# A change to a kernel

A Trainium2 kernel in raw Bass. Each change is traced through the code before it is run; then its result is given, and at the end why.

## The inputs

From the reference program:

~~~python
D_MODEL = 1024
BATCH = 1
SEQ = 128
DEPTH = 2
DEC_BATCH = 1
DEC_SEQ = 128
PAST_LEN = 128
GRID_W = 64
N_EVEN = (DEPTH + 1) // 2
N_ODD = DEPTH // 2
HEAD_DIM = 64
NAT_HEADS = 8
NAT_WIN_H = 8
NAT_WIN_W = 16
DIFF_HEADS = 4
NAT_WIDTH = NAT_HEADS * HEAD_DIM
DIFF_WIDTH = DIFF_HEADS * 2 * HEAD_DIM
EVEN_IN = 3 * NAT_WIDTH + 3 * DIFF_WIDTH
EVEN_OUT = NAT_WIDTH + DIFF_WIDTH
ROPE_THETA = 10000.0
Q_BLOCK = 128
DN_HEADS = 8
DN_DK = 128
DN_DV = 128
DN_QK_WIDTH = DN_HEADS * DN_DK
DN_WIDTH = DN_HEADS * DN_DV
DN_CONV_CH = 2 * DN_QK_WIDTH + DN_WIDTH
DN_CONV = 3
DN_CHUNK = 64
ODD_IN = DN_CONV_CH + 4 * DN_HEADS + DN_WIDTH
N_EXPERTS = 16
N_GROUPS = 4
EXPERTS_PER_GROUP = N_EXPERTS // N_GROUPS
TOP_K = 2
EXPERT_FF = 512
ALPHA = (2 * DEPTH) ** 0.25
BETA = (8 * DEPTH) ** -0.25
EPS = 1e-5
kernel_name = 'nat_diffattn_deltanet_moe_diffusion_step'
F32 = jnp.float32
~~~

The reference program's inputs, by name, type and shape:

~~~text
x_prompt: float32 [1, 128, 1024]
x_sample: float32 [1, 128, 1024]
cache_nat_k: float32 [1, 1, 128, 8, 64]
cache_nat_v: float32 [1, 1, 128, 8, 64]
cache_diff_k: float32 [1, 1, 128, 4, 2, 64]
cache_diff_v: float32 [1, 1, 128, 4, 128]
state_delta: float32 [1, 1, 2, 8, 128, 128]
c: float32 [1, 1024]
c_ctx: float32 [1024]
w_in_even: float32 [1, 1024, 3072]
w_out_even: float32 [1, 1024, 1024]
nat_bias: float32 [1, 8, 15, 31]
diff_lam: float32 [1, 4, 64]
diff_subln: float32 [1, 128]
w_in_odd: float32 [1, 1024, 4128]
conv_odd: float32 [1, 3, 3072]
a_log_odd: float32 [1, 2, 8]
dt_bias_odd: float32 [1, 2, 8]
onorm_odd: float32 [1, 128]
w_out_odd: float32 [1, 1024, 1024]
ada_w: float32 [2, 1024, 6144]
ada_b: float32 [2, 6144]
ln_g: float32 [2, 2, 1024]
ln_b: float32 [2, 2, 1024]
router_w: float32 [1024, 16]
router_b: float32 [16]
moe_wg: float32 [2, 16, 1024, 512]
moe_wu: float32 [2, 16, 1024, 512]
moe_wd: float32 [2, 16, 512, 1024]
~~~

## The kernel

This version passes the check below. Parts that the changes do not touch are left out, as marked.

~~~python
from contextlib import ExitStack
import math
import concourse.bass as bass
from concourse import mybir
P = 128
D = 1024
KC = D // P
T = 256
SLOT = 4096
RING = 6
DEPTH = 2
N_EXP = 16
# ... lines 13 to 20 stand in the diff
LEVELS = 7
# ... lines 22 to 28 left out
for _n, _w in (("ident", 128), ("mean", 128), ("le", 128), ("gt", 128), ("ge", 128), ("lt", 128),
# ... lines 30 to 32 left out
N_CONST = _at
# ... lines 34 to 36 left out
for _n, _w in (("cond", KC * 2), ("ada_b", 192), ("ln_g", 4 * 16), ("ln_b", 4 * 16), ("router", KC * 16),
               ("router_b", 16), ("subln", 1), ("onorm", 1), ("conv", 24 * 3), ("a_log", 16),
               ("dt_bias", 16), ("w_ab", KC * 32)):
# ... lines 40 to 42 left out
def build_program(nc, slots, x_t, consts, even_consts, params, nat_kc, nat_vc, diff_kc, diff_vc, nat_bias, lam_in, state0,
                  y_out, nk_out, nv_out, dk_out, dv_out, st_out):
    ctx = ExitStack()
    with ctx:
        def sb(name, shape):
            return ctx.enter_context(nc.sbuf_tensor(name, shape, F32))
        ring = sb("ring", [P, RING, SLOT])
        res = sb("res", [P, KC, T])
        act_t = sb("act_t", [P, KC, T])
        cst = sb("cst", [P, N_CONST])
        par = sb("par", [P, N_PARAM])
        mod = sb("mod", [P, 192])
# ... lines 55 to 61 stand in the diff
            return cst[:, a:b]
# ... lines 63 to 68 left out
        ident = c_("ident")
        sems = {}
        def S(name):
            if name not in sems:
                sems[name] = ctx.enter_context(nc.semaphore(name))
            return sems[name]
        slot_full = [S(f"slot_full{k}") for k in range(RING)]
        slot_free = [S(f"slot_free{k}") for k in range(RING)]
        mod_v = mod[:, :].rearrange("p (l j c s) -> p l j c s", l=DEPTH, j=6, c=KC)
# ... lines 78 to 85 left out
        cond_t = take(16)
# ... lines 87 to 107 left out
        o_ss = take(16)
# ... lines 109 to 114 stand in the diff
                a_at[0] = 0
            a_at[0] += n
            assert a_at[0] <= 17408, a_at[0]
# ... lines 118 to 162 left out
        for w, f in zip(sets, free_q):
# ... lines 164 to 166 left out
        s0 = act_t[:, :, :].rearrange("p c n -> p (c n)").rearrange("p (d h n) -> p d h n", d=2, h=HEADS)
        def bcast(ap, n):
            return ap.unsqueeze(2).to_broadcast([ap.shape[0], ap.shape[1], n])
        block = ctx.enter_context(nc.Block())
        class Chain:
            def __init__(self, eng, name):
                self.eng, self.sem, self.n, self.off = eng, S(name), 0, None
            def link(self, ins):
                ins.then_inc(self.sem, 1)
                self.n += 1
                self.eng.wait_ge(self.sem, self.n if self.off is None else self.off + self.n)
            def enter(self, i, per):
# ... lines 179 to 184 stand in the diff
                self.n = self.mark + times * self.per
        meet_n = {}
        def meet(eng, name):
            meet_n[name] = meet_n.get(name, 0) + 1
            eng.drain().then_inc(S("phase_done"), 1)
            eng.wait_ge(S("phase_done"), 4 * meet_n[name])
        def at_ring(n0, off=0):
            return (n0 + off) % RING, (n0 + off) // RING
        def wait_slot(eng, n0, off=0, turns=None):
            k, t = at_ring(n0, off)
            if turns is None:
                eng.wait_ge(slot_full[k], 16 * (t + 1))
# ... lines 197 to 221 stand in the diff
            sl = slice(site * 16, site * 16 + 16)
            shift, scale = (mod_v[:, l, j + i].rearrange("p c s -> p (c s)") for i in range(2))
            ch.link(dve.tensor_scalar(scale, scale, 1.0, None, ALU.add))
            ch.link(dve.tensor_tensor(mod_g[:, sl], p_("ln_g")[:, sl], scale, ALU.mult))
            ch.link(dve.tensor_tensor(mod_b[:, sl], p_("ln_b")[:, sl], scale, ALU.mult))
            ch.link(dve.tensor_tensor(mod_b[:, sl], mod_b[:, sl], shift, ALU.add))
        def ln_pe(pe, site):
            for half, (name, src) in enumerate((("ln_mean", res), ("ln_var", act_t))):
                if half == 1:
                    pe.wait_ge(S("ln_sq"), site + 1)
                for c in range(KC):
                    last = pe.matmul(bank[6 + half][:, 0:T], c_("mean"), src[:, c, :], start=(c == 0), stop=(c == KC - 1))
                last.then_inc(S(name), 1)
        def ln_act(act, ch, site):
            act.wait_ge(S("ln_centred"), site + 1)
            act.activation(act_t[:, :, :], res[:, :, :], ACT.Square).then_inc(S("ln_sq"), 1)
# ... lines 238 to 240 left out
            act.activation(t, t, ACT.Exp, scale=-0.5).then_inc(S("ln_rstd"), 1)
        def ln_dve(dve, ch, site):
            dve.wait_ge(S("ln_mean"), site + 1)
            mean = bank[6][:, 0:T].unsqueeze(1).to_broadcast([P, KC, T])
            dve.tensor_tensor(res[:, :, :], res[:, :, :], mean, ALU.subtract).then_inc(S("ln_centred"), 1)
# ... lines 246 to 274 left out
        def second_round(eng, i, n, layer, body, skipped=None):
# ... lines 276 to 281 left out
        def first_slot(eng, i, n, most=2 * T):
# ... lines 283 to 287 left out
        def moe_pe(pe, layer, n0):
# ... lines 289 to 322 left out
            def gate_up_products(n, par, window, wait):
                for m in range(2):
                    k = (n0 + 3 * n + m) % RING
                    if wait:
                        wait_slot(pe, n0, 3 * n + m, wait[0])
# ... lines 328 to 341 left out
            def gate_up(i, n):
                at = first_slot(pe, i, n)
                gate_up_products(n, n % 2, bass.ds(at, P), (i,)).then_inc(S("gu_done"), 1)
                second_round(pe, i, n, L, lambda base: round2(i, n, base))
                pe.wait_ge(S("round2"), nth(i, n) * N_R2 + (N_R2 + 16 * N_R2 * L))
            def round2(i, n, base):
                at = first_slot(pe, i, n, 2 * T - CAP)
                if not (i is None and n == 0):
                    pe.wait_ge(S("he_ready"), nth(i, n) + 16 * L)
                gate_up_products(n, 1 - n % 2, bass.ds(at + CAP, P), None).then_inc(S("round2"), 1)
                wait_slot(pe, n0, 3 * n + 2, i)
# ... lines 353 to 357 left out
            def down(i, n):
                wait_slot(pe, n0, 3 * n + 2, i)
# ... lines 360 to 387 left out
        def moe_act(act, ch, layer, n0):
            L = layer
            act.wait_ge(S("logits"), L + 1)
            act.activation(scores, bank[0][:, 0:32], ACT.Exp, scale=-1.0).then_inc(S("sig_exp"), 1)
            for n in range(4):
                s, q = n // 2, n % 2
                act.wait_ge(S("htok_done"), 4 * L + n + 1)
                act.activation(h_tok[:, s, q * 512:(q + 1) * 512], bank[2 + n][:, :], ACT.Copy).then_inc(S("htok_copied"), 1)
            for c in range(KC):
                act.wait_ge(S("xg_done"), c + 1 + 8 * L)
                act.activation(xg[:, c, 0:512], bank[2 + c % 4][:, :], ACT.Copy).then_inc(S("xg_copied"), 1)
# ... lines 399 to 403 left out
            act.sem_inc(S("y_copied"), 4)
            def silu(i, n):
                act.wait_ge(S("gu_done"), nth(i, n) + (1 + 16 * L))
                act.activation(sg[:, n % 2, :], bank[n % 2][:, :], ACT.Silu).then_inc(S("silu_done"), 1)
                def body(base):
                    act.wait_ge(S("round2"), base + 1)
                    act.activation(sg2, bank[1 - n % 2][:, :], ACT.Silu).then_inc(S("round2"), 1)
                    at = first_slot(act, i, n, 2 * T - CAP)
# ... lines 412 to 417 left out
                for m in range(2):
                    act.sem_inc(slot_free[at_ring(n0, 3 * n + m)[0]], 1)
            def y_copy(i, n):
                at = first_slot(act, i, n)
# ... lines 422 to 427 left out
                act.sem_inc(slot_free[at_ring(n0, 3 * n + 2)[0]], 1)
# ... lines 429 to 441 left out
        def moe_dve(dve, ch, layer, n0):
# ... lines 443 to 524 left out
            def he_product(i, n):
# ... lines 526 to 530 left out
                second_round(dve, i, n, L, body, lambda: dve.sem_inc(S("round2"), N_R2))
# ... lines 532 to 548 left out
        def out_pe(pe, layer, n0):
            for q in range(2):
                k = wait_slot(pe, n0, q)
# ... lines 552 to 559 left out
        def out_dve(dve, ch, layer, n0):
            for q in range(2):
                for b in range(2):
                    dve.wait_ge(S("mix_done"), 4 * layer + 2 * q + b + 1)
                    for o in range(2):
                        for s in range(2):
                            c = 4 * q + 2 * b + o
                            r = res[:, c, s * P:(s + 1) * P]
                            last = dve.scalar_tensor_tensor(r, bank[2 * q + b][:, o * T + s * P:o * T + (s + 1) * P],
                                                            gate_col(layer, 2, c, s), r, ALU.mult, ALU.add)
                dve.sem_inc(slot_free[at_ring(n0, q)[0]], 1)
            ch.link(last)
        BATCHES = [(s, d, hq) for s in range(2) for hq in range(2) for d in range(2)]
        def lev(b2, lv, u):
            return b2 * 2 * (LEVELS - 1) + 2 * (lv - 1) + u + 1
        def delta_pe(pe):
            def tr(i):
# ... lines 577 to 579 left out
                for s in range(2):
# ... lines 581 to 587 stand in the diff
                for c in range(KC):
                    last = pe.matmul(bank[i % 3][:, 0:T], w[:, c, (i % 4) * P:(i % 4 + 1) * P], act_t[:, c, :],
                                     start=(c == 0), stop=(c == KC - 1))
# ... lines 591 to 612 stand in the diff
                last = pe.matmul(bank[7][:, i * 16:i * 16 + 16], c_(m), gv[:, :, d, :], start=True, stop=True)
# ... lines 614 to 616 left out
            for n in range(8):
# ... lines 618 to 620 left out
                for j in range(4):
                    h = 4 * hq + j
                    last = pe.transpose(bank[n % 4][:, j * P:(j + 1) * P],
                                        dqkv[:, s, w * 1024 + h * P:w * 1024 + (h + 1) * P], ident)
# ... lines 625 to 627 left out
            for b2 in range(4):
# ... lines 629 to 643 left out
                for u in range(2):
                    b = 2 * b2 + u
                    w = sets[u]
                    pe.wait_ge(S("xt0_ready"), b + 1)
                    for j in range(4):
# ... lines 649 to 659 stand in the diff
                        if lv == 1:
                            pe.wait_ge(S("x0_copied"), 2 * b2 + u + 1)
                        else:
                            pe.wait_ge(S("x_summed"), lev(b2, lv - 1, u))
# ... lines 664 to 667 left out
                    for u in range(2):
                        w = sets[u]
                        pe.wait_ge(S("ly_copied"), lev(b2, lv, u))
                        if lv == 1:
                            pe.wait_ge(S("at_ready"), 2 * b2 + u + 1)
# ... lines 673 to 680 left out
                for u in range(2):
# ... lines 682 to 684 left out
                    if s == 1:
                        pe.wait_ge(S("s0_in"), 16)
                        pe.wait_ge(S("x_summed"), lev(b2, LEVELS - 2, u))
# ... lines 688 to 721 left out
            for s in range(2):
                pe.wait_ge(S("do_ready"), s + 1)
                for q in range(2):
                    for j in range(4):
                        c = 4 * q + j
                        last = pe.transpose(bank[2 * s + q][:, j * P:(j + 1) * P],
                                            o_d[:, s, c * P:(c + 1) * P], ident)
# ... lines 729 to 731 left out
            out_pe(pe, 1, OOUT0)
        def delta_act(act, ch):
            ab = ab_raw.rearrange("p (s n) -> p s n", s=2)
            for i in range(24):
# ... lines 736 to 739 left out
                    act.wait_ge(S("conv_sum"), i - 2)
# ... lines 741 to 747 stand in the diff
            act.wait_ge(S("conv_sum"), 24)
            act.activation(conv_o[:, 23 % 3], conv_o[:, 23 % 3], ACT.Silu).then_inc(S("conv_done"), 1)
            for q in range(2):
                for s in range(2):
# ... lines 752 to 758 stand in the diff
            act.activation(beta.rearrange("p (s n) -> p s n", s=2), ab[:, :, 16:32], ACT.Exp, scale=-1.0)\
# ... lines 760 to 763 left out
            act.activation(qk_ss, qk_ss, ACT.Exp, scale=-0.5).then_inc(S("qk_rs"), 1)
# ... lines 765 to 767 left out
            for i, (dst, d) in enumerate(((ev, 0), (ev, 1), (kv, 0), (kv, 1))):
# ... lines 769 to 771 left out
            for n in range(8):
                w, s, hq = n // 4, (n // 2) % 2, n % 2
                act.wait_ge(S("qkt_done"), n + 1)
                act.activation(qk_t[:, w, s, 4 * hq:4 * hq + 4, :], bank[n % 4][:, :].rearrange("p (h n) -> p h n", h=4),
                               ACT.Copy).then_inc(S("qkt_copied"), 1)
            for b2 in range(4):
                for u in range(2):
                    b = 2 * b2 + u
# ... lines 780 to 783 left out
                for u in range(2):
                    b = 2 * b2 + u
                    w = sets[u]
                    act.wait_ge(S("x0_done"), b + 1)
# ... lines 788 to 796 stand in the diff
                        act.activation(w["Y"], bank[3 * u][:, :].rearrange("p (h n) -> p h n", h=4), ACT.Copy)\
                           .then_inc(S("ly_copied"), 1)
                for u in range(2):
                    b = 2 * b2 + u
                    s, d, hq = BATCHES[b]
                    if s == 0:
# ... lines 803 to 805 left out
                        act.activation(st_stage[:, u], bank[3 * u + 1][:, :].rearrange("p (h n) -> p h n", h=4), ACT.Copy)\
# ... lines 807 to 809 left out
            act.activation(o_ss, o_ss, ACT.Exp, scale=-0.5).then_inc(S("o_rs"), 1)
            for s in range(2):
                for q in range(2):
                    act.wait_ge(S("dot_done"), 2 * s + q + 1)
                    act.activation(act_t[:, 4 * q:4 * q + 4, s * P:(s + 1) * P],
                                   bank[2 * s + q][:, :].rearrange("p (h n) -> p h n", h=4), ACT.Copy,
                                   scale=p_("onorm")).then_inc(S("dot_copied"), 1)
            act.wait_ge(S("dot_copied"), 4)
            act.sem_inc(S("dot_banks_free"), 1)
        def delta_pool(pool, ch):
# ... lines 820 to 833 left out
            for b2 in range(4):
# ... lines 835 to 850 left out
                for lv in range(LEVELS):
                    for u in range(2):
# ... lines 853 to 855 left out
                        if lv == 0:
                            pool.wait_ge(S("lt_ready"), b + 1)
                            ch.link(pool.tensor_tensor(w["XT"], w["LT"], mask4(lvl[:, d, 0]), ALU.mult))
                            pool.tensor_tensor(w["XT"], w["XT"], mask4(ident), ALU.add).then_inc(S("xt0_ready"), 1)
                        else:
                            if lv >= 2:
                                pool.wait_ge(S("ly_done"), lev(b2, lv - 1, u))
                            pool.tensor_tensor(w["LM"], w["LT"], mask4(lvl[:, d, lv]), ALU.mult).then_inc(S("lm_ready"), 1)
# ... lines 864 to 875 left out
        def delta_dve(dve, ch):
# ... lines 877 to 882 left out
            for i in range(24):
# ... lines 884 to 888 left out
                ch.link(dve.scalar_tensor_tensor(y, z[:, :, 1:129], cw[:, i, 1:2], y, ALU.mult, ALU.add))
# ... lines 890 to 897 stand in the diff
            ch.link(dve.tensor_tensor(xv, ab[:, :, 0:16], p_("dt_bias").unsqueeze(1).to_broadcast([P, 2, 16]), ALU.add))
# ... lines 899 to 906 left out
                              negA.unsqueeze(1).to_broadcast([P, 2, 16]), ALU.mult).then_inc(S("g_ready"), 1)
# ... lines 908 to 913 stand in the diff
                ch.link(dve.tensor_tensor(dsq, qk, qk, ALU.mult))
# ... lines 915 to 928 left out
            for b2 in range(4):
                for u in range(2):
                    b = 2 * b2 + u
# ... lines 932 to 936 left out
                    dve.tensor_tensor(w["AT"], w["DT"], ps(3 * u + 2), ALU.mult).then_inc(S("at_ready"), 1)
# ... lines 938 to 945 stand in the diff
                        if lv < LEVELS - 1:
                            ch.link(dve.tensor_tensor(w["X"], w["X"], ps(3 * u + 2), ALU.add))
                        dve.tensor_tensor(w["XT"], w["XT"], ps(3 * u + 1), ALU.add).then_inc(S("x_summed"), 1)
                        dve.wait_ge(S("x_summed"), lev(b2, lv, u))
                for u in range(2):
                    b = 2 * b2 + u
                    s, d, hq = BATCHES[b]
                    w = sets[u]
                    if s == 1:
# ... lines 955 to 958 left out
                        oo = o_d[:, s, 512 * hq:512 * hq + 512].rearrange("p (h n) -> p h n", h=4)
# ... lines 960 to 964 left out
                    dve.sem_inc(S("xt_final"), 1)
                for u in range(2):
                    b = 2 * b2 + u
# ... lines 968 to 971 left out
                for u in range(2):
                    b = 2 * b2 + u
# ... lines 974 to 976 left out
                    oo = o_d[:, s, 512 * hq:512 * hq + 512].rearrange("p (h n) -> p h n", h=4)
# ... lines 978 to 981 left out
# ... lines 982 to 988 stand in the diff
# ... lines 989 to 991 left out
            for s in range(2):
                oo = o_d[:, s, :].rearrange("p (h n) -> p h n", h=8)
                ch.link(dve.tensor_tensor(oo, oo, bcast(o_ss[:, s * 8:s * 8 + 8], P), ALU.mult))
                dve.tensor_tensor(o_d[:, s, :], o_d[:, s, :], dgate[:, s, :], ALU.mult).then_inc(S("do_ready"), 1)
            out_dve(dve, ch, 1, OOUT0)
        PAIRS = [(kind, s, c) for kind in range(2) for s in range(2) for c in range(4)]
        @block.tensor
# ... lines 999 to 1012 stand in the diff
                for c in range(KC):
# ... lines 1014 to 1019 stand in the diff
                col = (0, 512, 1536, 2048)[wi]
                if n >= 2:
                    pe.wait_ge(S("ht_copied"), n - 1)
                for j in range(4):
                    last = pe.transpose(bank[4 + n % 2][:, j * P:(j + 1) * P], qkv[:, s, col + j * P:col + (j + 1) * P], ident)
                last.then_inc(S("ht_done"), 1)
            pe.wait_ge(S("ht_copied"), 8)
            pe.wait_ge(S("even_in"), 112)
            def sc(p):
                kind, s, c = PAIRS[p]
                if p >= 2:
                    pe.wait_ge(S("exp_done"), 2 * (p - 1))
                for j in range(2):
                    bk = bank[p % 2 + 6 * j]
# ... lines 1034 to 1036 left out
                    last = pe.matmul(bk[:, 0:P], q, heads_t[r, 2 * kind + 1, s, c, :], start=True, stop=not biased_)
                    if biased_:
                        last = pe.matmul(bk[:, 0:P], ident, bias[:, 2 * c + j, :], start=False, stop=True)
                    if s == 1:
                        cache = nkc if kind == 0 else dkc
                        last = pe.matmul(bk[:, P:2 * P], q, cache[r, c, :], start=True, stop=True)
# ... lines 1043 to 1073 left out
                last.then_inc(S("pv_done"), 1)
# ... lines 1075 to 1088 stand in the diff
                if kind == 1:
                    pe.wait_ge(S("o_normed"), 1)
                for j in range(4):
                    last = pe.transpose(bank[g][:, j * P:(j + 1) * P], o_tok[:, s, kind * 512 + j * P:kind * 512 + (j + 1) * P], ident)
                last.then_inc(S("ot_done"), 1)
            pe.wait_ge(S("ot_copied"), 4)
            out_pe(pe, 0, EOUT0)
# ... lines 1096 to 1098 left out
            moe_pe(pe, 0, MOE0)
# ... lines 1100 to 1106 left out
            moe_pe(pe, 1, MOE1)
# ... lines 1108 to 1110 left out
            for s in range(2):
                for q in range(2):
                    for j in range(4):
                        last = pe.transpose(bank[2 * s + q][:, j * P:(j + 1) * P], res[:, 4 * q + j, s * P:(s + 1) * P], ident)
                    last.then_inc(S("yt_done"), 1)
        @block.scalar
        def _(act):
# ... lines 1118 to 1125 stand in the diff
                q, s = n // 2, n % 2
                if q in (3, 4) and s == 1:
                    continue
                act.wait_ge(S("proj_done"), n + 1)
                dst = qkv[:, s, q * 512:(q + 1) * 512]
                act.activation(dst, bank[n % 4][:, :], ACT.Copy, scale=(0.125 if q in (0, 3) else 1.0))\
                   .then_inc(S("proj_act"), 1)
                act.wait_ge(S("proj_act"), 1 + len([m for m in range(n) if not (m // 2 in (3, 4) and m % 2 == 1)]))
# ... lines 1134 to 1140 stand in the diff
                wi, s = n // 2, n % 2
                act.wait_ge(S("ht_done"), n + 1)
                act.activation(heads_t[:, wi, s], bank[4 + n % 2][:, :].rearrange("p (c n) -> p c n", c=4), ACT.Copy)\
                   .then_inc(S("ht_copied"), 1)
            def ptc(p):
# ... lines 1146 to 1150 left out
                act.activation(probs_t[:, p % 2].rearrange("p j n -> p (j n)")[:, 0:n], bank[2 + p % 2][:, 0:n], ACT.Copy)\
                   .then_inc(S("pt_copied"), 1)
            def oc(g):
                kind, s = g // 2, g % 2
                act.wait_ge(S("pv_done"), 4 * g + 4)
                act.activation(o_tok[:, s, kind * 512:(kind + 1) * 512], bank[4][:, :], ACT.Copy)\
                   .then_inc(S("o_copied"), 1)
            for p in range(18):
                if p < 16:
# ... lines 1160 to 1163 left out
                    for j in range(2):
                        act.wait_ge(S("max_done"), 2 * p + j + 1)
# ... lines 1166 to 1173 stand in the diff
                    oc((p - 2) // 4)
            act.wait_ge(S("o_ms"), 1)
            ch.link(act.activation(rms[:, 0:8], rms[:, 0:8], ACT.Ln))
            act.activation(rms[:, 0:8], rms[:, 0:8], ACT.Exp, scale=-0.5).then_inc(S("o_rms"), 1)
            for g in range(2):
                act.wait_ge(S("ot_done"), g + 1)
                act.activation(act_t[:, 0:4, g * P:(g + 1) * P], bank[g][:, :].rearrange("p (c n) -> p c n", c=4), ACT.Copy)\
                   .then_inc(S("ot_copied"), 1)
            for g in range(2):
                act.wait_ge(S("ot_done"), g + 3)
                act.activation(act_t[:, 4:8, g * P:(g + 1) * P], bank[2 + g][:, :].rearrange("p (c n) -> p c n", c=4),
                               ACT.Copy, scale=sub_g).then_inc(S("ot_copied"), 1)
# ... lines 1186 to 1188 left out
            moe_act(act, ch, 0, MOE0)
# ... lines 1190 to 1196 left out
            moe_act(act, ch, 1, MOE1)
# ... lines 1198 to 1200 left out
            for g in range(4):
                s, q = g // 2, g % 2
                act.wait_ge(S("yt_done"), g + 1)
                act.activation(y_tok[:, s, q * 512:(q + 1) * 512], bank[g][:, :], ACT.Copy).then_inc(S("y_ready"), 1)
        @block.vector
# ... lines 1206 to 1214 stand in the diff
                ch.link(dve.tensor_copy(ln_scaled[:, 64 * i + 48:64 * i + 64], p_(name)[:, 48:64]))
            ch.link(dve.tensor_scalar(sub_g, p_("subln"), 1.0 - (0.8 - 0.6 * math.exp(0.0)), None, ALU.mult))
            dve.wait_ge(S("even_in"), 112)
            lamp = lam_p.rearrange("p (a b n) -> p a b n", a=2, b=2)
# ... lines 1219 to 1230 stand in the diff
                t1 = rope_1.rearrange("p (h n) -> p h n", h=8)
# ... lines 1232 to 1241 left out
                if q == 3:
# ... lines 1243 to 1249 stand in the diff
            def mxp(p):
# ... lines 1251 to 1255 left out
                                      AX, ALU.max, negate=True).then_inc(S("max_done"), 1)
# ... lines 1257 to 1264 stand in the diff
                kind, s, c = PAIRS[q]
# ... lines 1266 to 1285 left out
            for s in range(2):
# ... lines 1287 to 1293 stand in the diff
            meet(dve, "dve")
            ln_dve(dve, ch, 0)
            meet(dve, "dve")
            moe_dve(dve, ch, 0, MOE0)
# ... lines 1298 to 1304 left out
            moe_dve(dve, ch, 1, MOE1)
            meet(dve, "dve")
            ln_dve(dve, ch, 3)
            meet(dve, "dve")
# ... lines 1309 to 1317 stand in the diff
                    sp.dma_start(ring[:, k, :], slots[bass.ds(turn * RING + (RING + k), 1)].rearrange("a p n -> (a p) n")).then_inc(slot_full[k], 16)
        @block.gpsimd
        def _(pool):
            ch = Chain(pool, "pool_step")
# ... lines 1322 to 1336 stand in the diff
            meet(pool, "pool")
# ... lines 1338 to 1351 left out
def shape_constants():
# ... lines 1353 to 1357 left out
    lv = []
# ... lines 1359 to 1375 left out
    out["rank16"] = np.broadcast_to(16.0 - np.arange(16), (P, 16))
    return [np.ascontiguousarray(np.concatenate([np.asarray(out[n], f) for n in names], 1)) for names in (CONST_W, EVEN_W)]
def kernel(**inputs):
    import numpy as np
    import concourse.bacc as bacc
    from concourse.bass_utils import run_bass_kernel_spmd as run
    a = {k: np.asarray(v) for k, v in inputs.items()}
    def rows(w, n):
        k, m = w.shape
        return w.reshape(k // P, P, m // n, n).transpose(2, 1, 0, 3).reshape(m // n, P, (k // P) * n)
    def feat(v):
        v = v.reshape(v.shape[:-1] + (-1, P))
        return np.moveaxis(v, -1, 0)
    def moe_slots(l):
        g = np.stack([np.stack([rows(a["moe_wg"][l, e], FF)[0], rows(a["moe_wu"][l, e], FF)[0],
                                rows(a["moe_wd"][l, e], D)[0]]) for e in range(N_EXP)])
# ... lines 1392 to 1400 stand in the diff
        return np.broadcast_to(v.reshape(1, -1), (P, v.size))
    par = {
        "cond": feat(np.stack([a["c_ctx"], a["c"][0]])).transpose(0, 2, 1).reshape(P, -1),
        "ada_b": np.repeat(feat(a["ada_b"]).reshape(P, 96), 2, axis=1),
        "ln_g": np.repeat(feat(a["ln_g"]).reshape(P, 32), 2, axis=1),
        "ln_b": np.repeat(feat(a["ln_b"]).reshape(P, 32), 2, axis=1),
        "router": rows(a["router_w"], 16)[0],
# ... lines 1408 to 1413 left out
        "w_ab": rows(np.ascontiguousarray(w_odd[:, 3072:3104]), 32)[0],
# ... lines 1415 to 1420 left out
    consts, even_consts = shape_constants()
# ... lines 1422 to 1440 left out
~~~

## The check

Each version is built for the chip and then run in the instruction-level simulator with its race detector on. The run must end, and the outputs must be finite and agree with the reference within bounds. A version can fail by a data race, a semaphore race, a deadlock, NaN or inf, wrong values, a read of memory that it has not written, or a refusal by the build. The simulator fills memory that was never written with NaN and refuses most reads of bytes that still belong to an earlier tile.

## Change 1, to the kernel above

~~~diff
--- before.py
+++ after.py
@@ -13,8 +13,11 @@
 FF = 512
 FC = FF // P
 HEADS = 8
-ADA_A, EIN0, ADA_B, EOUT0, MOE0, OIN0, ADA_C, OOUT0, MOE1, N_SLOTS = 0, 4, 10, 22, 24, 72, 80, 88, 90, 138
-SLOTS_FIRST, SLOTS_EVEN, SLOTS_ODD = 4, 12, 8
+EIN0, EOUT0, MOE0, OIN0, OOUT0, MOE1, N_SLOTS = 4, 22, 24, 72, 88, 90, 138
+ADA_SLOTS = (list(range(4)) + [EIN0 + 2 * q + 1 for q in range(6)] + [EIN0 + 12 + q for q in range(6)]
+             + [OIN0 + 2 * q + 1 for q in range(8)])
+POOL_JOBS = (0, 2, 10, 11, 12, 13, 14)
+ADA_FIRST, ADA_PROJ, ADA_EVEN, N_ADA = 4, 10, 16, 24
 CAP = 128
 ALPHA = (2 * DEPTH) ** 0.25
 EPS = 1e-5
@@ -55,7 +58,8 @@
         small = sb("small", [P, 680])
         arena = sb("arena", [P, 17408])
         flags = ctx.enter_context(nc.sbuf_tensor("flags", [P, 2, N_EXP], mybir.dt.int32))
-        ada_row = sb("ada_row", [2, 512])
+        ones = sb("ones", [P, 1])
+        ada_prod = sb("ada_prod", [P, 512])
         bank = [ctx.enter_context(nc.psum_tensor(f"bank{i}", [P, 512], F32)) for i in range(8)]
         def c_(name):
             a, b = CONST_W[name]
@@ -109,6 +113,7 @@
         ab_raw = take(64)
         rstd = arena[:, 0:T]
         o_d = sb("o_delta", [P, 2, 1024])
+        ada_acc = o_d[:, :, :].rearrange("p b (s n) -> p b s n", s=2)
         a_at = [0]
         def ar(n, reset=False):
             if reset:
@@ -179,6 +184,9 @@
                 self.off = i * per
                 self.mark = self.n
                 self.per = per
+            def post(self, ins):
+                ins.then_inc(self.sem, 1)
+                self.n += 1
             def leave(self, times):
                 assert self.n - self.mark == self.per, self.n - self.mark
                 self.off = None
@@ -197,25 +205,51 @@
             else:
                 eng.wait_ge(slot_full[k], turns * 16 + 16 * (t + 1))
             return k
-        def ada_rows(pe, n0, q, job, bk):
-            k = wait_slot(pe, n0, q)
+        def ada_part(eng, ch, streams, job, chunks=range(KC)):
+            k, t = at_ring(ADA_SLOTS[job])
             w = ring[:, k, :].rearrange("p (c n) -> p c n", c=KC)
+            if chunks[0] == 0:
+                eng.wait_ge(slot_full[k], 16 * (t + 1))
+                if job >= 2:
+                    eng.wait_ge(S("ada_sums"), job - 1)
+            for c in chunks:
+                for s in streams:
+                    acc, col = ada_acc[:, job % 2, s, :], cond_t[:, 2 * c + s:2 * c + s + 1]
+                    if c == 0:
+                        ins = eng.tensor_scalar(acc, w[:, c, :], col, None, ALU.mult)
+                    elif eng is nc.gpsimd:
+                        ch.link(eng.tensor_scalar(ada_prod[:, :], w[:, c, :], col, None, ALU.mult))
+                        ins = eng.tensor_tensor(acc, acc, ada_prod[:, :], ALU.add)
+                    else:
+                        ins = eng.scalar_tensor_tensor(acc, w[:, c, :], col, acc, ALU.mult, ALU.add)
+                    if c == KC - 1:
+                        ins.then_inc(S(f"ada_acc{s}"), 1)
+                    elif s == streams[0] and len(streams) == 2:
+                        ch.post(ins)
+                    else:
+                        ch.link(ins)
+            if 1 in streams and chunks[-1] == KC - 1:
+                for s in range(2):
+                    eng.wait_ge(S(f"ada_acc{s}"), job + 1)
+                eng.sem_inc(slot_free[k], 1)
+        def ada_dve(dve, ch, job, chunks=range(KC)):
+            ada_part(dve, ch, (0,) if job in POOL_JOBS else (0, 1), job, chunks)
+        def ada_pool(pool, ch, first, end):
+            for job in range(first, end):
+                if job in POOL_JOBS:
+                    ada_part(pool, ch, (1,), job)
+        def ada_sum(pe, job, bk):
+            for s in range(2):
+                pe.wait_ge(S(f"ada_acc{s}"), job + 1)
             if job >= 1:
                 pe.wait_ge(S("ada_stored"), job)
-            for c in range(KC):
-                last = pe.matmul(bk[0:2, :], cond_t[:, 2 * c:2 * c + 2], w[:, c, :], start=(c == 0), stop=(c == KC - 1))
-            last.then_inc(S("ada_rows"), 1)
-        def ada_columns(pe, job, bk):
-            pe.wait_ge(S("ada_copied"), job + 1)
             for m in range(4):
-                last = pe.transpose(bk[:, 2 * m:2 * m + 2], ada_row[0:2, m * P:(m + 1) * P], ident[0:2, 0:2])
-            last.then_inc(S("ada_columns"), 1)
-        def ada_copy(act, n0, q, job, bk):
-            act.wait_ge(S("ada_rows"), job + 1)
-            act.activation(ada_row[:, :], bk[0:2, :], ACT.Copy).then_inc(S("ada_copied"), 1)
-            act.sem_inc(slot_free[at_ring(n0, q)[0]], 1)
+                for s in range(2):
+                    last = pe.matmul(bk[:, 2 * m + s:2 * m + s + 1], ada_acc[:, job % 2, s, m * P:(m + 1) * P], ones[:, :],
+                                     start=True, stop=True)
+            last.then_inc(S("ada_sums"), 1)
         def ada_store(dve, job, bk):
-            dve.wait_ge(S("ada_columns"), job + 1)
+            dve.wait_ge(S("ada_sums"), job + 1)
             sl = slice(8 * job, 8 * job + 8)
             dve.tensor_tensor(mod[:, sl], bk[:, 0:8], p_("ada_b")[:, sl], ALU.add).then_inc(S("ada_stored"), 1)
         def fold_norm(dve, ch, site, l, j):
@@ -581,7 +615,7 @@
                     last = pe.transpose(bank[4 + i % 2][:, s * P:(s + 1) * P], conv_o[:, i % 3, s, :], ident)
                 last.then_inc(S("tok_done"), 1)
             for i in range(24):
-                k = wait_slot(pe, OIN0, i // 4)
+                k = wait_slot(pe, OIN0, 2 * (i // 4))
                 if i >= 3:
                     pe.wait_ge(S("z_copied"), i - 2)
                 w = ring[:, k, :].rearrange("p (c n) -> p c n", c=KC)
@@ -591,22 +625,26 @@
                 last.then_inc(S("z_done"), 1)
                 if i >= 2:
                     tr(i - 2)
+                if i % 4 == 3 and i >= 7:
+                    ada_sum(pe, ADA_EVEN + i // 4 - 1, bank[6])
             tr(22)
             tr(23)
             pe.wait_ge(S("z_copied"), 24)
             for q in range(2):
-                k = wait_slot(pe, OIN0, 6 + q)
+                k = wait_slot(pe, OIN0, 2 * (6 + q))
                 w = ring[:, k, :].rearrange("p (c n) -> p c n", c=KC)
                 for s in range(2):
                     for c in range(KC):
                         last = pe.matmul(bank[2 * q + s][:, :], act_t[:, c, s * P:(s + 1) * P], w[:, c, :],
                                          start=(c == 0), stop=(c == KC - 1))
                     last.then_inc(S("dg_done"), 1)
+                ada_sum(pe, ADA_EVEN + 5 + q, bank[5])
             for s in range(2):
                 for c in range(KC):
                     last = pe.matmul(bank[6][:, s * 32:s * 32 + 32], act_t[:, c, s * P:(s + 1) * P],
                                      p_("w_ab")[:, c * 32:c * 32 + 32], start=(c == 0), stop=(c == KC - 1))
             last.then_inc(S("ab_done"), 1)
+            ada_sum(pe, N_ADA - 1, bank[5])
             pe.wait_ge(S("g_ready"), 1)
             gv = g_tok.rearrange("p (s d h) -> p s d h", s=2, d=2)
             for i, (m, d) in enumerate((("le", 0), ("ge", 1), ("gt", 0), ("lt", 1))):
@@ -649,11 +687,6 @@
                         last = pe.transpose(bank[3 * u][:, j * P:(j + 1) * P], w["XT"][:, j, :], ident)
                     last.then_inc(S("x0_done"), 1)
                 for lv in range(1, LEVELS):
-                    if lv in (2, 4):
-                        q = 2 * b2 + lv // 2 - 1
-                        ada_rows(pe, ADA_C, q, SLOTS_FIRST + SLOTS_EVEN + q, bank[6])
-                    if lv in (3, 5):
-                        ada_columns(pe, SLOTS_FIRST + SLOTS_EVEN + 2 * b2 + (lv - 1) // 2 - 1, bank[7])
                     for u in range(2):
                         w = sets[u]
                         pe.wait_ge(S("lm_ready"), lev(b2, lv, u))
@@ -741,7 +774,7 @@
                 act.activation(zpad[:, i % 3, :, 1:129], bank[i % 3][:, 0:T].rearrange("p (s n) -> p s n", s=2),
                                ACT.Copy).then_inc(S("z_copied"), 1)
                 if i % 4 == 3:
-                    act.sem_inc(slot_free[at_ring(OIN0, i // 4)[0]], 1)
+                    act.sem_inc(slot_free[at_ring(OIN0, 2 * (i // 4))[0]], 1)
                 if i >= 1:
                     act.wait_ge(S("conv_sum"), i)
                     act.activation(conv_o[:, (i - 1) % 3], conv_o[:, (i - 1) % 3], ACT.Silu).then_inc(S("conv_done"), 1)
@@ -752,7 +785,7 @@
                     act.wait_ge(S("dg_done"), 2 * q + s + 1)
                     act.activation(dgate[:, s, q * 512:(q + 1) * 512], bank[2 * q + s][:, :], ACT.Silu)\
                        .then_inc(S("dg_copied"), 1)
-                act.sem_inc(slot_free[at_ring(OIN0, 6 + q)[0]], 1)
+                act.sem_inc(slot_free[at_ring(OIN0, 2 * (6 + q))[0]], 1)
             act.wait_ge(S("sp_abs"), 1)
             ch.link(act.activation(sp_b, sp_b, ACT.Exp, scale=-1.0))
             act.activation(sp_b, sp_b, ACT.Ln, bias=1.0).then_inc(S("sp_ln"), 1)
@@ -788,9 +821,6 @@
                     act.activation(w["X"], bank[3 * u][:, :].rearrange("p (h n) -> p h n", h=4), ACT.Copy)\
                        .then_inc(S("x0_copied"), 1)
                 for lv in range(1, LEVELS):
-                    if lv in (2, 4):
-                        q = 2 * b2 + lv // 2 - 1
-                        ada_copy(act, ADA_C, q, SLOTS_FIRST + SLOTS_EVEN + q, bank[6])
                     for u in range(2):
                         w = sets[u]
                         act.wait_ge(S("ly_done"), lev(b2, lv, u))
@@ -890,8 +920,15 @@
                 dve.scalar_tensor_tensor(y, z[:, :, 2:130], cw[:, i, 2:3], y, ALU.mult, ALU.add).then_inc(S("conv_sum"), 1)
                 if i >= 3:
                     to_tok(i - 3)
+                ada_dve(dve, ch, ADA_EVEN + i // 4, range(2 * (i % 4), 2 * (i % 4) + 2))
+                if i % 4 == 1 and i >= 9:
+                    ada_store(dve, ADA_EVEN + i // 4 - 2, bank[6])
             for i in range(21, 24):
                 to_tok(i)
+            ada_store(dve, ADA_EVEN + 4, bank[6])
+            for q in range(6, 8):
+                ada_dve(dve, ch, ADA_EVEN + q)
+                ada_store(dve, ADA_EVEN + q - 1, bank[5])
             dve.wait_ge(S("ab_done"), 1)
             ch.link(dve.tensor_copy(ab, bank[6][:, 0:64].rearrange("p (s n) -> p s n", s=2)))
             xv = sp_x.rearrange("p (s n) -> p s n", s=2)
@@ -908,6 +945,7 @@
             ch.link(dve.tensor_scalar(beta, beta, 1.0, None, ALU.add))
             ch.link(dve.reciprocal(beta, beta))
             ch.link(dve.tensor_scalar(nbeta, beta, -1.0, None, ALU.mult))
+            ada_store(dve, N_ADA - 1, bank[5])
             dve.wait_ge(S("tok_copied"), 24)
             for s in range(2):
                 qk = dqkv[:, s, 0:2048]
@@ -938,8 +976,6 @@
                 for u in range(2):
                     dve.wait_ge(S("x0_copied"), 2 * b2 + u + 1)
                 for lv in range(1, LEVELS):
-                    if lv in (3, 5):
-                        ada_store(dve, SLOTS_FIRST + SLOTS_EVEN + 2 * b2 + (lv - 1) // 2 - 1, bank[7])
                     for u in range(2):
                         w = sets[u]
                         dve.wait_ge(S("dx_done"), lev(b2, lv, u))
@@ -982,7 +1018,7 @@
                     if s == 0:
                         dve.wait_ge(S("st_ready"), b + 1)
                     dve.sem_inc(S("batch_end"), 1)
-            dve.wait_ge(S("ada_stored"), SLOTS_FIRST + SLOTS_EVEN + SLOTS_ODD)
+            dve.wait_ge(S("ada_stored"), N_ADA)
             fold_norm(dve, ch, 2, 1, 3)
             for s in range(2):
                 ch.link(dve.tensor_tensor(dsq[:, s * 1024:(s + 1) * 1024], o_d[:, s, :], o_d[:, s, :], ALU.mult))
@@ -999,14 +1035,13 @@
         def _(pe):
             pe.wait_ge(S("params_in"), 16)
             pe.wait_ge(S("consts_in"), 16)
-            pe.wait_ge(S("cond_ready"), 1)
-            for q in range(SLOTS_FIRST):
-                ada_rows(pe, ADA_A, q, q, bank[q % 2])
-                ada_columns(pe, q, bank[2 + q % 2])
+            pe.wait_ge(S("ones_set"), 1)
+            for q in range(ADA_FIRST):
+                ada_sum(pe, q, bank[6])
             meet(pe, "pe")
             for n in range(12):
                 q, s = n // 2, n % 2
-                k = wait_slot(pe, EIN0, q)
+                k = wait_slot(pe, EIN0, 2 * q)
                 w = ring[:, k, :].rearrange("p (c n) -> p c n", c=KC)
                 if n >= 4:
                     pe.wait_ge(S("proj_copied"), n - 3)
@@ -1014,6 +1049,9 @@
                     last = pe.matmul(bank[n % 4][:, :], act_t[:, c, s * P:(s + 1) * P], w[:, c, :],
                                      start=(c == 0), stop=(c == KC - 1))
                 last.then_inc(S("proj_done"), 1)
+                if s == 1 and q >= 1:
+                    ada_sum(pe, ADA_FIRST + q - 1, bank[6])
+            ada_sum(pe, ADA_PROJ - 1, bank[6])
             pe.wait_ge(S("proj_copied"), 12)
             for n in range(8):
                 wi, s = n // 2, n % 2
@@ -1075,14 +1113,12 @@
             for p in range(18):
                 if p < 16:
                     sc(p)
-                if p < SLOTS_EVEN:
-                    ada_rows(pe, ADA_B, p, SLOTS_FIRST + p, bank[5])
                 if 1 <= p < 17:
                     pt(p - 1)
                 if p >= 2:
                     pv(p - 2)
-                if p < SLOTS_EVEN:
-                    ada_columns(pe, SLOTS_FIRST + p, bank[5])
+                if p % 2 == 1 and 3 <= p < 15:
+                    ada_sum(pe, ADA_PROJ + (p - 3) // 2, bank[5])
             for g in range(4):
                 kind, s = g // 2, g % 2
                 pe.wait_ge(S("o_copied"), 4)
@@ -1118,8 +1154,8 @@
             ch = Chain(act, "act_step")
             act.wait_ge(S("params_in"), 16)
             act.activation(cond_t, p_("cond"), ACT.Silu).then_inc(S("cond_ready"), 1)
-            for q in range(SLOTS_FIRST):
-                ada_copy(act, ADA_A, q, q, bank[q % 2])
+            act.wait_ge(S("x_in"), 16)
+            act.activation(res[:, :, :], act_t[:, :, :], ACT.Copy, scale=ALPHA).then_inc(S("alpha_x"), 1)
             meet(act, "act")
             act.activation(lam_w[:, 0:2], lam_w[:, 0:2], ACT.Exp).then_inc(S("lam_exp"), 1)
             for n in range(12):
@@ -1134,7 +1170,7 @@
                 act.wait_ge(S("proj_copied"), n) if n else None
                 act.sem_inc(S("proj_copied"), 1)
                 if s == 1:
-                    act.sem_inc(slot_free[at_ring(EIN0, q)[0]], 1)
+                    act.sem_inc(slot_free[at_ring(EIN0, 2 * q)[0]], 1)
                 if s == 0 and q in (1, 2, 4, 5):
                     act.sem_inc(S("kv_out_ready"), 1)
             for n in range(8):
@@ -1166,8 +1202,6 @@
                         act.activation(probs[:, p % 2, j, 0:nk], bank[p % 2 + 6 * j][:, 0:nk], ACT.Exp,
                                        bias=mx[:, 2 * p + j:2 * p + j + 1],
                                        accum_out=sums[:, 2 * p + j:2 * p + j + 1]).then_inc(S("exp_done"), 1)
-                if p < SLOTS_EVEN:
-                    ada_copy(act, ADA_B, p, SLOTS_FIRST + p, bank[5])
                 if 1 <= p < 17:
                     ptc(p - 1)
                 if p >= 2 and (p - 2) % 4 == 3:
@@ -1206,9 +1240,14 @@
         def _(dve):
             ch = Chain(dve, "dve_step")
             dve.wait_ge(S("params_in"), 16)
-            for q in range(SLOTS_FIRST):
-                ada_store(dve, q, bank[2 + q % 2])
-            dve.wait_ge(S("ada_stored"), SLOTS_FIRST)
+            dve.memset(ones[:, :], 1.0).then_inc(S("ones_set"), 1)
+            dve.wait_ge(S("cond_ready"), 1)
+            for q in range(ADA_FIRST):
+                ada_dve(dve, ch, q)
+                if q >= 1:
+                    ada_store(dve, q - 1, bank[6])
+            ada_store(dve, ADA_FIRST - 1, bank[6])
+            dve.wait_ge(S("ada_stored"), ADA_FIRST)
             ch.link(dve.tensor_scalar(mod_v[:, 0, 1], mod_v[:, 0, 1], 1.0, None, ALU.add))
             for i, name in enumerate(("ln_g", "ln_b")):
                 ch.link(dve.tensor_scalar(ln_scaled[:, 64 * i:64 * i + 48], p_(name)[:, 0:48], ALPHA, None, ALU.mult))
@@ -1219,12 +1258,17 @@
             ch.link(dve.tensor_tensor(rope_1[:, 0:128].rearrange("p (a n) -> p a n", a=2), lamp[:, :, 0], lamp[:, :, 1], ALU.mult))
             ch.link(dve.tensor_reduce(lam_w[:, 0:2], rope_1[:, 0:128].rearrange("p (a n) -> p a n", a=2), AX, ALU.add))
             dve.wait_ge(S("x_in"), 16)
-            dve.wait_ge(S("pool_step"), 1)
+            dve.wait_ge(S("alpha_x"), 1)
             av = act_t[:, :, :].rearrange("p c (s n) -> p (c s) n", s=2)
             ch.link(dve.tensor_tensor(av, av, bcast(mod_v[:, 0, 1].rearrange("p c s -> p (c s)"), P), ALU.mult))
             ch.link(dve.tensor_tensor(av, av, bcast(mod_v[:, 0, 0].rearrange("p c s -> p (c s)"), P), ALU.add))
             meet(dve, "dve")
-            for q in (3, 4):
+            for q in range(6):
+                ada_dve(dve, ch, ADA_FIRST + q)
+                if q >= 1:
+                    ada_store(dve, ADA_FIRST + q - 1, bank[6])
+                if q not in (3, 4):
+                    continue
                 n = 2 * q + 1
                 dve.wait_ge(S("proj_done"), n + 1)
                 src = bank[n % 4][:, :].rearrange("p (h a b n) -> p h a b n", h=8, a=2, b=2)
@@ -1243,7 +1287,8 @@
                     ch.link(dve.tensor_scalar(dst, dst, 0.125, None, ALU.mult))
                 dve.wait_ge(S("proj_copied"), n)
                 dve.sem_inc(S("proj_copied"), 1)
-                dve.sem_inc(slot_free[at_ring(EIN0, q)[0]], 1)
+                dve.sem_inc(slot_free[at_ring(EIN0, 2 * q)[0]], 1)
+            ada_store(dve, ADA_PROJ - 1, bank[6])
             dve.wait_ge(S("lam_exp"), 1)
             ch.link(dve.tensor_tensor(lam_w[:, 2:3], lam_w[:, 1:2], lam_w[:, 0:1], ALU.subtract))
             ch.link(dve.tensor_scalar(lam_w[:, 3:4], lam_w[:, 2:3], -(0.8 - 0.6 * math.exp(0.0)), None, ALU.add))
@@ -1257,8 +1302,10 @@
             for p in range(17):
                 if p < 16:
                     mxp(p)
-                if 1 <= p <= SLOTS_EVEN:
-                    ada_store(dve, SLOTS_FIRST + p - 1, bank[5])
+                if p < 12:
+                    ada_dve(dve, ch, ADA_PROJ + p // 2, range(4 * (p % 2), 4 * (p % 2) + 4))
+                if p % 2 == 0 and 4 <= p < 16:
+                    ada_store(dve, ADA_PROJ + (p - 4) // 2, bank[5])
                 if p < 1:
                     continue
                 q = p - 1
@@ -1287,7 +1334,7 @@
                 oh = o_tok[:, s, 512:1024].rearrange("p (h n) -> p h n", h=4)
                 ch.link(dve.tensor_tensor(oh, oh, bcast(rms[:, 4 * s:4 * s + 4], P), ALU.mult))
             dve.sem_inc(S("o_normed"), 1)
-            dve.wait_ge(S("ada_stored"), SLOTS_FIRST + SLOTS_EVEN)
+            dve.wait_ge(S("ada_stored"), ADA_EVEN)
             fold_norm(dve, ch, 0, 0, 3)
             fold_norm(dve, ch, 1, 1, 0)
             out_dve(dve, ch, 0, EOUT0)
@@ -1309,9 +1356,10 @@
         @block.sync
         def _(sp):
             sp.dma_start(par[:, :], params).then_inc(S("params_in"), 16)
-            sp.dma_start(cst[:, :], consts).then_inc(S("consts_in"), 16)
             for k in range(RING):
                 sp.dma_start(ring[:, k, :], slots[k]).then_inc(slot_full[k], 16)
+                if k == ADA_FIRST - 1:
+                    sp.dma_start(cst[:, :], consts).then_inc(S("consts_in"), 16)
             with sp.Fori(0, N_SLOTS // RING - 1) as turn:
                 for k in range(RING):
                     sp.wait_ge(slot_free[k], turn + 1)
@@ -1322,15 +1370,17 @@
             pool.dma_start(act_t[:, :, :], x_t).then_inc(S("x_in"), 16)
             for dst, src in ((nkc, nat_kc), (nvc, nat_vc), (dkc, diff_kc), (dvc, diff_vc), (bias, nat_bias), (lam_p, lam_in), (even_c, even_consts)):
                 pool.dma_start(dst, src).then_inc(S("even_in"), 16)
-            pool.wait_ge(S("x_in"), 16)
-            ch.link(pool.tensor_scalar(res[:, :, :], act_t[:, :, :], ALPHA, None, ALU.mult))
+            pool.wait_ge(S("cond_ready"), 1)
+            ada_pool(pool, ch, 0, ADA_FIRST)
             pool.wait_ge(S("even_in"), 112)
             pool.wait_ge(S("consts_in"), 16)
             ch.link(pool.tensor_tensor(bias, bias, ec_("window").unsqueeze(1).to_broadcast([P, 8, P]), ALU.add))
             meet(pool, "pool")
+            ada_pool(pool, ch, ADA_FIRST, ADA_PROJ)
             pool.wait_ge(S("kv_out_ready"), 4)
             for w, out in ((1, nk_out), (2, nv_out), (4, dk_out), (5, dv_out)):
                 pool.dma_start(out, qkv[:, 0, w * 512:(w + 1) * 512]).then_inc(S("out_done"), 16)
+            ada_pool(pool, ch, ADA_PROJ, ADA_EVEN)
             pool.wait_ge(S("out_done"), 64)
             meet(pool, "pool")
             ln_pool(pool, ch, 0)
@@ -1392,9 +1442,15 @@
         return g.reshape(3 * N_EXP, P, SLOT)
     w_odd = a["w_in_odd"][0]
     ada = np.concatenate([rows(a["ada_w"][l], 512) for l in range(DEPTH)], 0)
-    slots = np.concatenate([ada[0:4], rows(a["w_in_even"][0], 512), ada[4:16], rows(a["w_out_even"][0], 512), moe_slots(0),
-                            rows(np.concatenate([w_odd[:, :3072], w_odd[:, 3104:]], 1), 512), ada[16:24],
-                            rows(a["w_out_odd"][0], 512), moe_slots(1)], 0)
+    order = {}
+    for at, block in ((MOE0, moe_slots(0)), (MOE1, moe_slots(1)), (EOUT0, rows(a["w_out_even"][0], 512)),
+                      (OOUT0, rows(a["w_out_odd"][0], 512))):
+        order.update({at + i: w for i, w in enumerate(block)})
+    for at, block in ((EIN0, rows(a["w_in_even"][0], 512)),
+                      (OIN0, rows(np.concatenate([w_odd[:, :3072], w_odd[:, 3104:]], 1), 512))):
+        order.update({at + 2 * i: w for i, w in enumerate(block)})
+    order.update(dict(zip(ADA_SLOTS, ada)))
+    slots = np.stack([order[i] for i in range(N_SLOTS)])
     x = np.stack([a["x_prompt"][0], a["x_sample"][0]])
     x_t = np.ascontiguousarray(x.reshape(2, P, KC, P).transpose(3, 2, 0, 1).reshape(P, KC, T))
     def rep(v):
~~~

### Trace

1. The hunks in order.
 - Slot map: `ADA_SLOTS` holds 4 + 6 + 6 + 8 = 24 jobs. `POOL_JOBS` is 0, 2, 10 to 14.
 - Buffers: `ones` [P,1] and `ada_prod` [P,512] replace `ada_row`. `ada_acc` views `o_d` as [P,2,2,512].
 - `Chain.post` increments without waiting.
 - `ada_part`, `ada_dve`, `ada_pool` and `ada_sum` replace the row and column helpers. Their new semaphores are `ada_acc0`, `ada_acc1` and `ada_sums`.
 - Delta phase: projection slots step by 2, sums go to `bank[6]` then `bank[5]`, and the ADA_C work leaves the level loop.
 - PE start: a wait on `ones_set` and four sums in `bank[6]`. Even projection: sums of jobs 4 to 9 in `bank[6]`. Attention: jobs 10 to 15 in `bank[5]`.
 - Scalar takes over `res = ALPHA * x` under `alpha_x`. Vector gets `memset(ones)` and the accumulations. Sync moves the `consts` load. Pool gets three `ada_pool` calls.
 - Host: `order` places the slots.

2. Slot map. EIN0 = 4 gives projections 4, 6, ..., 14 and ada slots 5, 7, ..., 15. Ada slots 16 to 21 follow, EOUT0 is 22 and MOE0 is 24. OIN0 = 72 gives projections 72 to 86 and ada slots 73 to 87, then OOUT0 is 88. The keys 0 to 137 are all filled by the host dictionary, each once. Slot numbering is sound.

3. Same-engine dependencies on Vector. Job 1 has streams (0, 1). At c = 0, stream 0 is posted and stream 1 linked, so the wait covers both increments before c = 1 reads either accumulator. At c = 7 the increments go to `ada_acc0` and `ada_acc1`. Job 0 has stream (0,), where `len(streams) == 2` is false, so every step is linked. The Vector page names such a semaphore as one cure between a write and a read, and it is present.

4. Pool products. `ada_prod` is written, linked, then read by the add, which is linked up to c = 6. After c = 7 Pool waits `ada_acc0` and `ada_acc1` for job + 1 before the next product. Is that last wait bound to Pool's own increment? That depends on who increments `ada_acc1`.

5. `ins.then_inc(S(f"ada_acc{s}"), 1)` is executed by whichever engine owns stream 1. Pool does it for jobs 0, 2, 10 to 14, Vector for the rest. `ada_acc0` has only Vector as a source, and its count follows the job order.

6. First trips for `ada_acc1`. Pool: `wait_ge(cond_ready, 1)`, then job 0 with waits on `slot_full[0]` only, then the increment. Vector: job 0 stream 0, then `ada_dve` of job 1. The guard is `if job >= 2: eng.wait_ge(S("ada_sums"), job - 1)`, which skips job 1. Vector waits `slot_full[1]`, runs 16 operations and increments `ada_acc1`. Does Vector wait for Pool's job 0 before that? `ada_store(q - 1)` comes after `ada_dve(q)`, and the wait on both accumulators follows the increment. Nothing orders the two increments.

7. The waiter is PE: `pe.wait_ge(S("ada_acc1"), 1)` for job 0. The value 1 can come from Pool's job 0 or from Vector's job 1. If Vector arrives first, PE reads `ada_acc[:, 0, 1, :]` while Pool is still adding. Pool has 15 operations with a wait after each but the last; Vector has about 24. Pool may well arrive first in time, but no semaphore line enforces it.

8. Next trip. Pool's job 2 waits `ada_sums` >= 1, meaning only that job 0 was summed. It can increment `ada_acc1` while Vector's job 1 is unfinished. PE's wait for 2 is again ambiguous.

9. Middle and late trips. Pool's job 10 waits `ada_sums` >= 9, that is job 8, so Vector's job 9 is unordered with it. `kv_out_ready` >= 4 does not cover Vector's job 9. Vector's job 15 waits `ada_sums` >= 14, that is job 13, while Pool's job 14 may still be open. Within 11 to 14 Pool orders itself. Jobs 16 to 23 are all Vector's.

10. The code elsewhere takes pains over a shared counter: `proj_copied` is incremented by Scalar and Vector, each after `wait_ge(S("proj_copied"), n)`. `ada_acc1` has no such line before its increment. `phase_done` is shared too, but its wait needs all four contributions.

11. PSUM `bank[6]` at the start of attention. PE issues `ada_sum(9)` into it, then waits `proj_copied` 12, `ht_copied` 8 and `even_in`. Then `sc(0)` writes `bank[p % 2 + 6 * j]`, so bank 6 for j = 1, with no wait for p = 0 in the printed lines. Vector reads bank 6 in `ada_store(dve, ADA_PROJ - 1, bank[6])`, after its last `proj_copied` increment (n = 9). `ht_copied` is Scalar's. No printed line gives PE `ada_stored` >= 10 before `sc(0)`; lines 1034 to 1036 are left out. This looks like a second fault, an unordered bank access, later in the run.

12. Other banks. In the delta phase, `ada_sum` of job 21 writes `bank[5]`, which also received `tr(23)`. It waits `ada_stored` >= 21, and `ada_store` of job 20 follows the `to_tok(21..23)` calls on Vector. The body of `to_tok` is left out. The `w_ab` matmul into bank 6 follows a sum that waited for job 20's store, so that reuse is closed. Each `start=True` product is complete in itself, so clearing bits in the bank loses nothing.

13. `ada_acc` and `o_d`. Vector waits `ada_sums` 24 in the store of job 23, before its `o_d` writes in the batches. `ones` is set before `ones_set`. `res` is written by Scalar while Vector waits `alpha_x` before altering `act_t`. All three close.

14. Progress. DMA order needs slot 11 after slot 5 is freed (job 4) and slot 10 after slot 4. Vector's job 7 needs `ada_sums` 6, issued by PE after n = 5. PE at n = 11 needs `proj_copied` 8, which includes Vector's n = 7, reached after the store of job 6. Job 10's sum at p = 3 needs Pool, whose `kv_out_ready` is met by projection 5. No cycle appears.

15. Weighing. The unordered increments of `ada_acc1` exist on every schedule and are met at the first job, before any attention work. The bank 6 hazard comes later. The run is expected to be stopped for a semaphore race on `ada_acc1`; a data-race report on bank 6 or on `ada_acc` is the next candidate.

Verdict before the run: it fails with a semaphore race (chance of passing: 4 in 100).

### Result

The version failed with a semaphore race.

~~~text
SemaphoreRace: Pool (I-9050) waits for semaphore $116 ada_acc1 >= 1, which can be met by DVE (I-6820) (incremented it to 1) and also by Pool (I-9047) (incremented it to 2): on hardware the wait may pass after either.
~~~

## Trying a fix

Steps 6 and 7 found it. Pool's I-9050 is its own closing `ada_acc1` >= 1 wait for job 0; DVE's I-6820, the increment to 1, is job 1's, and Pool's I-9047, to 2, is job 0's. Increments need job order. Step 11's `bank[6]` reuse is likely unordered too.

~~~diff
--- before.py
+++ after.py
@@ -216,4 +216,6 @@
                 for s in streams:
                     acc, col = ada_acc[:, job % 2, s, :], cond_t[:, 2 * c + s:2 * c + s + 1]
+                    if s == 1 and c == KC - 1 and job >= 1:
+                        eng.wait_ge(S("ada_acc1"), job)
                     if c == 0:
                         ins = eng.tensor_scalar(acc, w[:, c, :], col, None, ALU.mult)
@@ -1064,4 +1066,5 @@
             pe.wait_ge(S("ht_copied"), 8)
             pe.wait_ge(S("even_in"), 112)
+            pe.wait_ge(S("ada_stored"), ADA_PROJ)
             def sc(p):
                 kind, s, c = PAIRS[p]
~~~

Each increment of `ada_acc1` to job + 1 now follows a wait for job, so an uncounted increment always comes after the counted ones, at every handover: jobs 0 to 3, 9 to 10 and 14 to 15. The waits look only to earlier jobs, so no cycle appears. PE's wait for 10 stores precedes the scores and needs nothing from them. The left-out lines and another hidden bank or accumulator race remain the risk. Chance of passing: 84 in 100.

The patched version passed the check.

The pass confirms that both added waits build and run without a reported race or deadlock; a chip run was not made. The wait for `job` cures the counter fault, because every handover of stream 1 is now ordered. It gives up some overlap: in jobs 1, 3 and 15 Vector's last stream 1 step waits for Pool's preceding job, and in jobs 2 and 10 Pool's last step waits for Vector's. The `ada_stored` hunk was not run alone and rests partly on left-out lines, so its need is not proven.

## Why change 1 failed

Where every increment is 1, as here, a wait for a count tells which job is done only if an increment that it did not count is ordered after the wait, or after the increments that it counted. The message shows a wait for 1 that either of two unordered increments can meet; the rule is how a wait for at least a count works. Before the change each ada semaphore had one source: `ada_rows` and `ada_columns` came from PE, `ada_copied` from Scalar and `ada_stored` from Vector.

A chip could be harmed. By the code, PE's wait for job 0 can pass on Vector's job 1 while Pool is still adding into `ada_acc[:, 0, 1, :]`, so the sum would be partial. Whether `consts_in` usually hides this is not run.

The trace in hindsight. Steps 5 and 6 decided it.

Step 7 is too narrow in "The waiter is PE". Pool waits for 1 as well, and its wait is the one reported. "Pool may well arrive first in time" did not hold in the simulated run, where Vector's increment came first.

Step 3 is false in "every step is linked". For job 0 only c = 0 to 6 are linked; c = 7 takes the `ada_acc0` increment.

Step 11 rested partly on left-out lines. The patched version adds `pe.wait_ge(S("ada_stored"), ADA_PROJ)` before `sc`, but no run had the counter mended without that line, so whether the bank 6 fault would have been reported is not known. Step 12 left the body of `to_tok` open.

To carry over. When work that shares one completion semaphore is split between two engines, list every incrementer for each waited value, the engine's own waits included, and look for a line that orders each uncounted increment after the wait or after the counted increments. Check the first jobs separately where a guard such as `if job >= 2` skips them.
